# A change to a kernel

A Trainium2 kernel in Tile. Each change is traced through the code before it is run; then its result is given, and at the end why.

## The inputs

From the reference program:

~~~python
D_MODEL = 1024
BATCH = 1
SEQ = 128
DEPTH = 2
DEC_BATCH = 1
DEC_SEQ = 1024
PAST_LEN = 128
GRID_W = 64
MIX_W = 1024
GROUP_W = 256
DIFF_HEADS = 4
DIFF_QK = 32
DIFF_V = 64
DIFF_REP = 2
FNET_GROUPS = 4
FNET_CH = 64
MLA_HEADS = 4
MLA_Q_RANK = 192
MLA_KV_RANK = 128
MLA_NOPE = 64
MLA_ROPE = 32
MLA_V = 64
GQA_HEADS = 4
GQA_KV_HEADS = 2
GQA_DIM = 64
GQA_REP = GQA_HEADS // GQA_KV_HEADS
D_FF = 4 * D_MODEL
N_MOD = 6
Q_BLOCK = 128
ROPE_THETA = 10000.0
EPS = 1e-6
DIFF_SCALE = DIFF_QK ** -0.5
MLA_SCALE = (MLA_NOPE + MLA_ROPE) ** -0.5
GQA_SCALE = GQA_DIM ** -0.5
SPLITS = (DIFF_HEADS * 2 * DIFF_QK, DIFF_HEADS * 2 * DIFF_QK, DIFF_HEADS * DIFF_V,
          FNET_GROUPS * FNET_CH, MLA_Q_RANK, MLA_KV_RANK, MLA_ROPE,
          GQA_HEADS * GQA_DIM, GQA_KV_HEADS * GQA_DIM, GQA_KV_HEADS * GQA_DIM)
IN_W = 1888
kernel_name = "hybrid_diffusion_parallel_groups_step"
~~~

The reference program's inputs, by name, type and shape:

~~~text
x_prompt: float32 [1, 128, 1024]
x_sample: float32 [1, 1024, 1024]
cache_diff_k: float32 [1, 2, 128, 4, 64]
cache_diff_v: float32 [1, 2, 128, 4, 64]
cache_mla_ckv: float32 [1, 2, 128, 128]
cache_mla_krope: float32 [1, 2, 128, 32]
cache_gqa_k: float32 [1, 2, 128, 2, 64]
cache_gqa_v: float32 [1, 2, 128, 2, 64]
c: float32 [1, 1024]
c_ctx: float32 [1024]
norm_mix_g: float32 [2, 1024]
norm_mlp_g: float32 [2, 1024]
ada_w: float32 [2, 1024, 6144]
ada_b: float32 [2, 6144]
w_in: float32 [2, 1024, 1888]
diff_lambda: float32 [2, 4, 32]
diff_subln_g: float32 [2, 64]
mla_q_norm_g: float32 [2, 192]
mla_w_uq: float32 [2, 192, 384]
mla_kv_norm_g: float32 [2, 128]
mla_w_ukv: float32 [2, 128, 512]
gqa_q_norm_g: float32 [2, 64]
gqa_k_norm_g: float32 [2, 64]
w_out: float32 [2, 1024, 1024]
mlp_w1: float32 [2, 1024, 4096]
mlp_w2: float32 [2, 4096, 1024]
final_norm_g: float32 [1024]
~~~

## The kernel

This version passes the check below. Parts that the changes do not touch are left out, as marked.

~~~python
# ... lines 1 to 6 stand in the diff
from concourse import bass_isa, mybir
from concourse._compat import with_exitstack
from concourse.masks import make_identity
F32 = mybir.dt.float32
F32R = mybir.dt.float32r
F16 = mybir.dt.float16
I32 = mybir.dt.int32
AF = mybir.ActivationFunctionType
# ... lines 15 to 18 left out
D = 1024
KT = 8
NL = 1024
NC = 128
NT = NL + NC
NK = NT + NC
NB = 3
TB = 384
# ... lines 27 to 39 left out
MAPS = (0, 1, 2, 3, 4, 5, 6, 7, 8, 10, 9, 11, 12, 13, 14, 15)
LEAD = 10
ORDER_Y = (2, 3, 0, 1, 6, 7, 4, 5)
XN = 1
T_ST = 4
B_ST = (2, 1)
WL_DVE = (1, 1, 1)
XL_DVE = (0, 1, 2, 3)
# ... lines 48 to 53 stand in the diff
IN_AT = 3
M_IN = 0
W_MIN = 10
ORDER = 'dcvu'
P_SQ = 2
P_NORM = 1
NL_DVE = (1, 3, 5, 7)
SQ_DVE = ()
# ... lines 62 to 66 left out
D_EP = 1
# ... lines 68 to 73 left out
class Buf:
    def __init__(self, t, f, page, lo, n):
        self.t, self.f, self.page, self.lo, self.n = t, f, page, lo, n
    def __getitem__(self, k):
        return self.t[k]
class Arena:
    UNIT = 384
    def __init__(self, pool, n):
        self.pool, self.n = pool, 0
        self.tiles = [None] * n
        self.kind = [None] * n
        self.since = [[0, 0, 0] for _ in range(n)]
# ... lines 86 to 89 left out
    def find(self, n, kind):
# ... lines 91 to 113 left out
    def get(self, shape, dt):
# ... lines 115 to 117 left out
        i, lo = self.find(n, dt == F32R)
# ... lines 119 to 148 left out
        self.bufs, self.h, self.l, self.hf, self.lf = bufs, h, l, hf, lf
WAIT = "wait"
PACE = "pace"
def run(*gens):
    live = [[g, n, 0] for g, n in gens]
    while live:
        live.sort(key=lambda e: e[2] / e[1])
        paced = False
        for e in live:
            try:
                r = next(e[0])
# ... lines 160 to 163 left out
            if r not in (WAIT, PACE):
# ... lines 165 to 169 left out
class Kern:
    def __init__(self, ctx, tc, I, O):
        self.tc, self.nc, self.I, self.O = tc, tc.nc, I, O
        self.const = ctx.enter_context(tc.tile_pool(name="const", bufs=1))
        sl = ctx.enter_context(tc.tile_pool(name="slots", bufs=1))
        self.small = ctx.enter_context(tc.tile_pool(name="small", bufs=4))
        self.psA = ctx.enter_context(tc.tile_pool(name="psA", bufs=2, space=PSUM))
        self.phase = ctx.enter_context(ExitStack())
        self.split_now = None
        dram = ctx.enter_context(tc.tile_pool(name="dram", bufs=1, space=DRAM))
        self.sb = Arena(sl, NPG)
        self.x_dram = dram.tile([D, NT], F32, name="x_dram")
        self.y_dram = dram.tile([KT, 128, NT], F32, name="y_dram")
        self.spill(dram)
        self.c_dram = dram.tile([2, D], F32, name="c_dram")
        self.n = 0
        self.cnt = 0
        self.nx = 0
        self.wpair = True
        self.todo = deque()
        self.pend = deque()
        self.late = []
        self.ready = set()
# ... lines 193 to 198 stand in the diff
        return self.sb.get(shape, dt)
    def w(self, shape, dt=F32):
        return self.sb.get(shape, dt)
    def pair(self, p=128, w=TB):
        if False:
            t = self.w([p, 2, w], F32R)
            return Pair((t,), t[:, 0, :], t[:, 1, :], t.f[:, 0, :], t.f[:, 1, :])
        a, b = self.q([p, w], F32R), self.q([p, w], F32R)
        return Pair((a, b), a.t, b.t, a.f, b.f)
    def free(self, *bufs):
        for b in bufs:
            if isinstance(b, Pair):
                self.free(*b.bufs)
            else:
                self.sb.put(b)
    def sm(self, shape, tag, dt=F32, bufs=None):
        self.n += 1
        return self.small.tile(shape, dt, tag=tag, name=f"{tag}_{self.n}", bufs=bufs)
    def ps(self, which):
        self.n += 1
        p = self.psA if which == "A" else self.pools[which]
        shape = {"B": [128, 2, 512], "X": [128, 256], "Y": [128, 256]}.get(which, [128, 512])
        return p.tile(shape, F32, tag=f"ps{which}", name=f"ps{which}_{self.n}")
    def bank(self):
        return self.ps("D")
    def banks(self, **pools):
# ... lines 225 to 229 left out
        for nm, n in pools.items():
            self.n += 1
            self.pools[nm] = self.phase.enter_context(self.tc.tile_pool(name=f"ps{nm}{self.n}", bufs=n, space=PSUM))
    def dma(self, out, in_):
        self.nc.sync.dma_start(out=out, in_=in_)
    def mm(self, out, lhsT, rhs, start, stop, skip=False):
        self.nc.tensor.matmul(out, lhsT=lhsT, rhs=rhs, start=start, stop=stop, skip_group_check=skip)
    def mm3(self, out, ah, al, bh, bl, start, stop):
        self.mm(out, ah, bh, start, False)
        self.mm(out, ah, bl, False, False)
        self.mm(out, al, bh, False, stop)
    def sub(self, eng, out, a, b):
        eng.tensor_tensor(out, a, b, ALU.subtract)
    def acopy(self, out, in_):
        self.nc.scalar.activation(out, in_, AF.Copy)
    def rstd(self, ss, n, inv_d):
        for y in self.rstd_steps(ss, n, inv_d, False):
            pass
        return y
    def rstd_steps(self, ss, n, inv_d, bits):
        nc = self.nc
        v = self.sm([128, n], "rv")
        for a, b, w in (inv_d if isinstance(inv_d, list) else [(0, n, inv_d)]):
            nc.vector.tensor_scalar(v[:, a:b], ss[:, a:b], w, EPS, op0=ALU.mult, op1=ALU.add)
        yield
        y = self.sm([128, n], "ry")
        if bits:
            g = self.sm([128, n], "rg", I32)
            nc.vector.tensor_scalar(g, v.bitcast(I32), 1, None, op0=ALU.arith_shift_right)
            yield
            nc.vector.tensor_scalar(y.bitcast(I32), g, -1, 0x5F3759DF, op0=ALU.mult, op1=ALU.add)
        else:
            g = self.sm([128, n], "rs")
# ... lines 263 to 265 left out
        nc.vector.tensor_scalar(v, v, -0.5, None, op0=ALU.mult)
        for _ in range(3 if bits else 1):
            yield
            w = self.sm([128, n], "rw")
            nc.vector.tensor_tensor(w, y, y, ALU.mult)
            yield
            nc.vector.tensor_tensor(w, w, v, ALU.mult)
            yield
            o = self.sm([128, n], "ro")
            nc.vector.scalar_tensor_tensor(o, w, 1.5, y, op0=ALU.add, op1=ALU.mult)
            y = o
# ... lines 277 to 282 stand in the diff
        make_identity(nc, self.ident)
        self.ones = cp.tile([128, 1], F32, name="ones")
        nc.vector.memset(self.ones, 1.0)
        cvec = self.q([16, 128])
        self.dma(cvec.t, I["cvec"])
        self.cols = cp.tile([128, 2, 32], F32, name="cols")
        self.dma(self.cols, I["cols"].rearrange("l p c -> p l c"))
# ... lines 290 to 294 left out
        nc.scalar.activation(e.t, cvec.t, AF.Exp, scale=-1.0)
        nc.vector.tensor_scalar(e.t, e.t, 1.0, None, op0=ALU.add)
        r = self.q([16, 128])
        nc.vector.reciprocal(r.t, e.t)
        nc.vector.tensor_tensor(r.t, r.t, cvec.t, ALU.mult)
        self.dma(self.c_dram[:].rearrange("s (k c) -> (s k) c", c=128), r.t)
        self.csil = cp.tile([128, 2, KT], F32, name="csil")
        p = self.ps("A")
        self.mm(p[:, 0:16], r.t, self.ident[0:16, 0:16], True, True)
        nc.vector.tensor_copy(self.csil, p[:, 0:16].rearrange("p (s k) -> p s k", s=2))
        pr = self.q([1, 2, 2, 32])
        nc.vector.tensor_tensor(pr.t, lam[:, :, 0:4:2, :], lam[:, :, 1:4:2, :], ALU.mult)
        ls = self.sm([1, 2, 2], "lam1", bufs=1)
        nc.vector.reduce_sum(ls, pr.t, axis=AX.X)
        le = self.sm([1, 2, 2], "lam2", bufs=1)
        nc.scalar.activation(le, ls, AF.Exp)
        nl = self.sm([1, 2], "lam3", bufs=1)
        nc.vector.tensor_tensor(nl, le[:, :, 1], le[:, :, 0], ALU.subtract)
        for l in range(DEPTH):
            li = 0.8 - 0.6 * math.exp(-0.3 * l)
            nc.vector.tensor_scalar(nl[:, l:l + 1], nl[:, l:l + 1], -li, None, op0=ALU.add)
        ones_r = self.sm([1, 128], "lam4", bufs=1)
        nc.vector.memset(ones_r, 1.0)
        p = self.ps("A")
        self.mm(p[:, 0:2], ones_r, nl, True, True)
# ... lines 320 to 330 left out
        self.mods = cp.tile([128, 2, 48, 2], F32, name="mods")
        nc.vector.memset(self.mods, 0.0)
        self.gs = cp.tile([128, 2, 2, 8, 2], F32, name="gs")
# ... lines 334 to 337 left out
    def mod_tiles(self, l, js, small=False, ahead=2, wait=False):
        nc = self.nc
        while wait and (self.done_o < NB or l and (l - 1, 5, 7) not in self.ready):
# ... lines 341 to 351 left out
        pend = deque()
        pos = 0
        while pos < len(fts) or pend:
# ... lines 355 to 360 left out
            for s in range(2):
                for i, (a, b) in enumerate(cuts):
                    acc = part[:, s, i:i + 1] if small else self.mods[:, l, ft, s:s + 1]
# ... lines 364 to 372 left out
    def mod_end(self, l, js, ks=range(KT)):
        nc = self.nc
        k0, n = ks[0], len(ks)
        for j in js:
# ... lines 377 to 380 left out
            if j in (1, 4):
                i = j // 3
                g = self.cols[:, l, 8 * i + k0:8 * i + k0 + n].unsqueeze(2).to_broadcast([128, n, 2])
                o = self.gs[:, l, i, k0:k0 + n]
                nc.vector.tensor_scalar(o, m, 1.0, None, op0=ALU.add)
                nc.vector.tensor_tensor(o, o, g, ALU.mult)
    def mod_first(self):
        nc = self.nc
        for half in range(2):
            acc = [self.bank() for _ in range(2)]
            for j in range(2):
                for g in range(4):
                    w = self.stage(self.I["ada_0"][half, j, g], [128, 2, 512])
                    for i in range(2):
                        k = 2 * g + i
                        self.mm(acc[j][0:2, :], self.csil[:, :, k], w[:, i, :], k == 0, k == KT - 1)
                    self.free(w)
                    yield
            p = self.ps("A")
            r = [self.w([2, 512]) for _ in range(2)]
            self.acopy(r[0].t, acc[0][0:2, :])
            nc.vector.tensor_copy(r[1].t, acc[1][0:2, :])
            for j in range(2):
                for i in range(4):
                    c = 8 * j + 2 * i
                    self.mm(p[:, c:c + 2], r[j][:, 128 * i:128 * i + 128], self.ident[0:2, 0:2], True, True)
            m = self.mods[:, 0, 0:16, :].rearrange("p (j k) s -> p j k s", j=2)[:, :, 4 * half:4 * half + 4, :]
# ... lines 408 to 410 left out
            yield
    def load_x(self, src, b):
        out = []
        for k in range(KT):
            x = self.q([128, TB])
            self.dma(x.t, src[128 * k:128 * k + 128, TB * b:TB * b + TB])
            out.append(x)
# ... lines 418 to 427 stand in the diff
    def norm_scale(self, b):
# ... lines 429 to 447 stand in the diff
        pb = yield from self.norm_scale(b)
        if own:
            for v in x:
                nc.vector.tensor_tensor(v.t, v.t, pb[:, 0:TB], ALU.mult)
        yield
        for k in range(KT):
            if own:
# ... lines 455 to 471 stand in the diff
        s = self.t(shape)
        self.dma(s.t, src)
        return s
    def split(self, s, shape, eng=None):
        nc = self.nc
        h = self.t(shape, F32R)
        self.acopy(h.t, s.t)
        lo = self.t(shape, F32R)
        self.sub(eng or nc.gpsimd, lo.t, s.t, h.f)
        self.free(s)
        return h, lo
    def pull(self, n=1):
        for _ in range(n):
            for g in list(self.todo)[:LIVE]:
                try:
                    next(g)
                except StopIteration:
                    self.todo.remove(g)
    def drain(self):
        while self.todo:
            self.pull()
            yield
    def qk_weights(self, l):
        while len(self.wqk) < 4:
            m = (0, 2, 1, 3)[len(self.wqk)]
            s = self.stage(self.I["w_qk"][l, m], [128, KT, 128])
            self.wqk.append(self.split(s, [128, KT, 128], self.nc.vector if l == 0 else None))
            yield
    def inproj(self, l, h, st, lead):
        nc, I = self.nc, self.I
        while l and self.done_m < IN_AT:
            yield WAIT
        self.sb.lim = LIM1
        for _ in self.qk_weights(l):
# ... lines 506 to 514 left out
        def splits(ss, n, i):
            jobs = list(zip(ss, (3, 3, 2), WL_DVE))
            return [self.split(s, [128, w, n], self.nc.vector if v else None) for s, w, v in (jobs[1:] if i else jobs[:1])]
        for b in range(NB):
            while len(h[b]) < KT:
                yield WAIT
            for i, m in enumerate((0, 2, 1, 3)):
                if (b, i) == B_ST:
                    nxt = stages(groups[0][0])
                if (b, i) == (2, 3):
                    first = splits(nxt, I[groups[0][0]].shape[-1], 0)
# ... lines 526 to 544 left out
        for gi, (nm, ev) in enumerate(groups):
# ... lines 546 to 552 left out
            for t in range(9):
                b, j = divmod(t, 3)
                if gi + 1 < len(groups):
                    if t == T_ST:
                        nxt = stages(groups[gi + 1][0])
                    if t == 8:
                        first = splits(nxt, I[groups[gi + 1][0]].shape[-1], 0)
# ... lines 560 to 583 left out
        pt = self.ps("A")
# ... lines 585 to 589 left out
    def ev_d(self, l, t, p, st):
# ... lines 591 to 596 left out
        ss = self.sm([128, 3, 2], "ssd")
# ... lines 598 to 604 left out
        for _ in range(Y_OUT):
# ... lines 606 to 616 left out
    def ev_c(self, l, t, p, st):
# ... lines 618 to 622 left out
        ss = self.sm([128, 2], "ss")
# ... lines 624 to 633 left out
        for _ in range(Y_OUT):
# ... lines 635 to 674 left out
        p = self.ps("A")
# ... lines 676 to 691 left out
        for _ in range(Y_ROT):
# ... lines 693 to 703 left out
        for _ in range(Y_ROT):
# ... lines 705 to 773 left out
    def prep_v(self, l, st):
        nc, I = self.nc, self.I
# ... lines 776 to 789 left out
        for c, v in enumerate(vs):
            src = v.rearrange("p (h d) -> p h d", h=6)
            self.vsplit(src[:, 0:4, :], sc[:, 0:4], st["vd"][c // 2][:, c % 2], 4)
            yield
            self.vsplit(src[:, 4:6, :], sc[:, 4:6], st["vg"][c // 5][:, c % 5], 2)
            yield
        self.free(cv, *st["v"])
    def split_q(self, src, w, eng=None):
        nc = self.nc
        h = self.q([128, w], F32R)
        self.acopy(h.t, src)
        lo = self.q([128, w], F32R)
        self.sub(eng or nc.vector, lo.t, src, h.f)
        return h, lo
    def fnet_ctx(self, l, st, os):
        nc, I = self.nc, self.I
        ch = st["ch"] = []
        for i in range(2):
            s = self.q([128, 128])
            self.dma(s.t, I["dft64"][i])
            ch.append(self.split_q(s.t, 128))
# ... lines 811 to 813 left out
        th, tl = self.split_q(s.t, 256)
        uh, ul = self.split_q(st["u"][2][:, 0, :], 256)
        yield
        for m in range(2):
            c = slice(128 * m, 128 * m + 128)
            pa = self.ps("A")
            self.mm3(pa[:, 0:256], uh[:, c], ul[:, c], th.t, tl.t, True, True)
            vh, vl = self.split_q(pa[:, 0:256], 256)
            yield
            yield
            pc = self.ps("A")
            self.mm3(pc[:, 0:256], ch[1][0].t, ch[1][1].t, vh.t, vl.t, True, True)
            d = self.q([128, 128])
            self.acopy(d.t, pc[:, 128:256])
            pb = self.ps("A")
            self.mm3(pb[:, 0:256], ch[0][0].t, ch[0][1].t, vh.t, vl.t, True, True)
            nc.vector.tensor_tensor(os[m][2][:, 256:384], pb[:, 0:128], d.t, ALU.subtract)
# ... lines 831 to 868 stand in the diff
            sb = self.t([128, 512])
            self.acopy(sb.t, pb)
            nc.vector.tensor_copy(o[0][:, 0:1], pa[:, 0:1])
            nc.vector.tensor_copy(o[1][:, 128:129], pc[:, 0:1])
            for d, k0, k1, op in ((o[0][:, 1:384], 1, 384, ALU.subtract), (o[1][:, 0:128], 384, 512, ALU.subtract),
                                  (o[1][:, 129:384][:, ::-1], 257, 512, ALU.add), (o[2][:, 0:256][:, ::-1], 1, 257, ALU.add)):
# ... lines 875 to 883 stand in the diff
        self.dma(self.y_dram[k, :, TB * b:TB * b + TB], o.t)
        self.free(o)
    def mla_w(self, l, st):
        nc, I = self.nc, self.I
        s = self.t([128, 2, 384])
        self.dma(s[:, 0, :], I["mla_w_uq"][l, 0:128, :])
        self.dma(s[0:64, 1, :], I["mla_w_uq"][l, 128:192, :])
        h, lo = self.t([128, 2, 384], F32R), self.t([128, 2, 384], F32R)
        for i, p in ((0, 128), (1, 64)):
            self.acopy(h[0:p, i, :], s[0:p, i, :])
            self.sub(nc.gpsimd, lo[0:p, i, :], s[0:p, i, :], h.f[0:p, i, :])
        self.free(s)
        st["wuq"] = (h, lo)
        st["ckv"] = []
        yield
        s = self.stage(I["mla_w_ukv"][l], [128, 512])
        st["wukv"] = self.split(s, [128, 512])
# ... lines 901 to 909 left out
        self.wr_mla(self.mk, 2, x, slice(0, 128), slice(NL, NT))
        self.free(s, x)
        yield
        yield from self.mla_k(st, st["cc"], 128, ((0, 128, NL),))
    def psplit(self, p, n):
        x = self.pair()
        self.acopy(x.h[:, 0:n], p[:, 0:n])
        self.sub(self.nc.vector, x.l[:, 0:n], p[:, 0:n], x.hf[:, 0:n])
# ... lines 918 to 921 left out
            p = self.ps("A")
# ... lines 923 to 935 left out
        for _ in range(Y_ROT):
# ... lines 937 to 955 left out
            p = self.ps("A")
# ... lines 957 to 978 left out
        p = self.ps("A")
# ... lines 980 to 1004 left out
    def stack(self, l, i, st):
        if i < 8:
            M = self.stack_diff(i, st)
            M["kind"] = 0
            M["acc"] = "X"
            M["epi"] = self.epi_diff(l, M, i, st)
        elif i < 12:
            M = self.stack_gqa(i, st)
            M["acc"] = "Y"
            h = (0, 2, 1, 3)[i - 8]
            M["kind"] = 1
            M["epi"] = self.epi_plain(M, h, 6 + h // 2, st)
        else:
            M = self.stack_mla(i - 12, st)
            M["acc"] = "Y"
            M["kind"] = 2
            M["epi"] = self.epi_plain(M, i - 12, 4 + (i - 12) // 2, st)
        return M
# ... lines 1023 to 1034 left out
    def stack_gqa(self, i, st):
# ... lines 1036 to 1049 left out
        M = {"max": (ar, ap, ka, oa), "scale": S_GQA,
# ... lines 1051 to 1060 left out
    def stack_mla(self, h, st):
# ... lines 1062 to 1070 left out
        M = {"max": (qr[0:96], qp[0:96], kk[0:96], own[0:96]), "mrow": (96, (qr, 8), (qp, 9)), "scale": S_MLA,
             "v": lambda c: st["vm"][c // 2][:, c % 2, h, :], "un": lambda: st["unm"][:, h:h + 1]}
        def late():
            ql, pl, kl, ol = part(1)
# ... lines 1075 to 1078 left out
    def smax(self, M):
# ... lines 1080 to 1082 left out
        mm = self.sm([128, 9], "mm", bufs=3)
        for t in range(8):
# ... lines 1085 to 1087 left out
            for i in range(2):
                p = self.ps("A")
                self.mm(p[:, 0:TB], qr[:, c], kk[:, TB * i:TB * i + TB], True, True)
                nc.vector.reduce_max(mx[:, t, i:i + 1], p[:, 0:TB], axis=AX.X)
                yield
            p = self.ps("A")
            self.mm(p[:, 0:256], qp[:, c], kk[:, 896:1152], True, True)
            self.mm(p[:, 256:512], qr[:, c], kk[:, 768:1024], True, True)
            nc.vector.reduce_max(mx[:, t, 2:3], p[:, 128:512], axis=AX.X)
            yield
        p = self.ps("A")
        self.mm(p[:, 0:128], qp[:, NL:NT], own[:, 0:128], True, True)
        nc.vector.reduce_max(mm[:, 8:9], p[:, 0:128], axis=AX.X)
        nc.vector.reduce_max(mm[:, 0:8], mx, axis=AX.X)
        p = self.ps("A")
        self.mm(p[0:9, 0:128], mm, self.ident, True, True)
        mr = self.sm([9, 128], "mr", F32R, bufs=3)
        nc.vector.tensor_scalar(mr, p[0:9, 0:128], -1.0, LN16 / M["scale"], op0=ALU.mult, op1=ALU.add)
# ... lines 1106 to 1109 left out
    def stav(self, M):
        nc = self.nc
        epi = M["epi"]
        np_ = len(M["pass"])
        acc = {}
        def scores(pieces):
            p = self.ps("B")
            n = 512 * len(pieces)
            src = p[:].rearrange("p a b -> p (a b)")[:, 0:n]
            for x, (b, c) in enumerate(pieces):
                for i, (qr, qp, kk, own, K) in enumerate(M["pass"]):
                    if b == 2:
                        self.mm(p[:, 0, 0:256], own[0:K, 0:128], qp[0:K, 896:1152], i == 0, i == np_ - 1)
                    else:
                        self.mm(p[:, x, :], kk[0:K, 128 * c:128 * c + 128],
                                (qr if c < 8 else qp)[0:K, 512 * b:512 * b + 512], i == 0, i == np_ - 1)
            if pieces[0][0] == 2:
# ... lines 1127 to 1138 stand in the diff
                low(nc.gpsimd)
            return pp
        def av(pieces, pp):
            for x, (b, c) in enumerate(pieces):
                first = b not in acc
                if first:
# ... lines 1145 to 1166 stand in the diff
            yield
        self.free(*M["free"])
    def nj(self, b):
        return 4 if b < 2 else 1
    def defer(self, n, f):
        self.late.append([n, f])
    def tick(self):
        for e in self.late:
            e[0] -= 1
        due = [e for e in self.late if e[0] <= 0]
        self.late = [e for e in self.late if e[0] > 0]
        for _, f in due:
            f()
# ... lines 1180 to 1186 stand in the diff
        r = self.sm([128, n], "er")
        nc.vector.reciprocal(r, o[:, 0:129 * n - 128:129] if n > 1 else o[:, 0:1])
        m = min(n, 3)
        o3 = o[:, 0:129 * m].rearrange("p (j c) -> p j c", j=m)
        d3 = dst[:, 0:m]
        nc.vector.reduce_sum(d3, o3[:, :, 1:129].rearrange("p j (t c) -> p j c t", t=2), axis=AX.X)
        nc.vector.scalar_tensor_tensor(d3, d3, un, r[:, 0:m].unsqueeze(2).to_broadcast([128, m, 64]), op0=ALU.mult,
                                       op1=ALU.mult)
        if n > 3:
# ... lines 1196 to 1201 stand in the diff
        for j in range(self.nj(b)):
            nc.tensor.transpose(pt[:, 128 * j:128 * j + 128], src[:, j, :], self.ident)
        self.free(src)
        if k == ORDER_Y[-1]:
            lo = 512 * b
            for t in range(NB):
                c0, c1 = max(lo, TB * t), min(lo + n, TB * t + TB)
                if c0 < c1:
                    if t not in self.ylast:
                        self.ylast[t] = self.pair()
                    x = self.ylast[t]
                    d = slice(c0 - TB * t, c1 - TB * t)
                    self.acopy(x.h[:, d], pt[:, c0 - lo:c1 - lo])
                    self.sub(nc.vector, x.l[:, d], pt[:, c0 - lo:c1 - lo], x.hf[:, d])
            return
        o = self.q([128, n])
        if g is None:
            self.acopy(o.t, pt[:, 0:n])
        elif Y_DVE:
            nc.vector.tensor_scalar(o.t, pt[:, 0:n], g, None, op0=ALU.mult)
        else:
            nc.scalar.activation(o.t, pt[:, 0:n], AF.Identity, scale=g)
        self.dma(self.y_dram[k, :, 512 * b:512 * b + n], o.t)
        self.free(o)
    def epi_plain(self, M, h, k, st):
        def epi(b, o):
            if h % 2 == 0:
                st["yp", k, b] = self.q([128, self.nj(b), 128])
            yp = st["yp", k, b]
            self.epi_norm(yp[:, :, 64 * (h % 2):64 * (h % 2) + 64], o, M["un"]())
            if h % 2 == 1:
                self.defer(D_YO, lambda: self.y_out(yp, k, b))
        return epi
    def epi_diff(self, l, M, i, st):
        nc = self.nc
        h, mp = divmod(i, 2)
        def epi(b, o):
            n = self.nj(b)
            if i % 4 == 0:
                st.setdefault("yp", {})[b] = self.q([128, n, 128])
                if b == 0:
                    st["dv"] = self.sm([128, 9, 2], "dv", bufs=1)
            yp = st["yp"][b]
            dst = yp[:, :, 64 * (h % 2):64 * (h % 2) + 64]
            if mp == 0:
                self.epi_norm(dst, o, M["un"]())
            else:
                s = self.q([128, n, 64])
                self.epi_norm(s.t, o, st["unl"][:, h:h + 1])
                nc.vector.tensor_tensor(dst, dst, s.t, ALU.add)
                nc.vector.tensor_tensor(s.t, dst, dst, ALU.mult)
                nc.vector.reduce_sum(st["dv"][:, 4 * b:4 * b + n, h % 2], s.t, axis=AX.X)
                self.free(s)
            if i % 4 == 3 and b == 2:
                steps = self.rstd_steps(st["dv"].rearrange("p a b -> p (a b)"), 18, 1.0 / 64, True)
                yps = [st["yp"][bb] for bb in range(NB)]
                def scale(bb, w):
                    m = self.nj(bb)
                    w3 = w.rearrange("p (a b) -> p a b", b=2)[:, 4 * bb:4 * bb + m]
                    v4 = yps[bb].t.rearrange("p j (c d) -> p j c d", c=2)
                    nc.vector.tensor_tensor(v4, v4, w3.unsqueeze(3).to_broadcast([128, m, 2, 64]), ALU.mult)
                    self.defer(D_YO, lambda: self.y_out(yps[bb], i // 4, bb, self.gsub[:, l:l + 1]))
                def step():
                    w = next(steps)
                    if w is None:
                        self.defer(1, step)
                    else:
                        for bb in range(NB):
                            self.defer(1 + D_SC * bb, lambda bb=bb: scale(bb, w))
                step()
        return epi
    def attention(self, l, st, Ms, side, out):
        nm = len(MAPS)
        def steps(i, n):
            if i < nm:
# ... lines 1277 to 1283 stand in the diff
                self.begin(l, i + 2, st, Ms)
            yield from steps(i + 1, 26)
            yield from steps(i + 2, SMX[MAPS[i] // 4])
        def mods(n):
            for _ in range(n):
                next(side, None)
                yield
        for i in range(nm):
            n = (25 if i + 1 < nm else 0) - (Ms[i + 1]["done"] if i + 1 < nm else 0) + (SMX[MAPS[i] // 4] if i + 2 < nm else 0)
            run((self.stav(Ms[i]), 20), (beside(i), max(n, 1)), (mods(MODS[i]), MODS[i] + 1), (out if i == nm - 1 else iter(()), 14))
        self.settle(0)
        while self.late:
            self.tick()
        self.free(*st["vd"], *st["vg"], *st["vm"])
    def begin(self, l, i, st, Ms):
        M = Ms[i] = self.stack(l, MAPS[i], st)
        M["gen"], M["done"] = self.smax(M), 0
    def y_pairs(self, y, b):
        ys = [self.q([128, TB]) for _ in ORDER_Y[:-1]]
# ... lines 1303 to 1306 left out
        for k, s in zip(ORDER_Y, ys):
            p = self.pair()
            self.nc.vector.tensor_copy(p.h, s.t)
            self.sub(self.nc.vector, p.l, s.t, p.hf)
# ... lines 1311 to 1313 left out
    def out_begin(self, l, C):
        C["y"], C["w"] = {}, {}
        C["stg"] = {0: self.stage(self.I["w_out"][l, 0], [128, KT, 128])}
        yield
        yield from self.y_pairs(C["y"], 0)
        C["w"][0] = self.split(C["stg"].pop(0), [128, KT, 128], self.nc.vector)
        C["stg"][1] = self.stage(self.I["w_out"][l, 1], [128, KT, 128])
        yield
    def outproj(self, l, x, C):
        nc, I = self.nc, self.I
# ... lines 1324 to 1328 left out
        for k in range(KT):
            x.append(self.t([128, NT]))
            self.dma(x[k].t, xsrc[128 * k:128 * k + 128, :])
        for b in range(NB):
            y[ORDER_Y[-1], b] = self.ylast.pop(b)
        while (l, 2, 7) not in self.ready:
            yield WAIT
        def unit(m, b):
            wh, wl = ws[m]
            p = self.bank()
            for i, k in enumerate(ORDER_Y):
                v = y[k, b]
                self.mm3(p[:, 0:TB], wh[:, k, :], wl[:, k, :], v.h, v.l, i == 0, i == KT - 1)
# ... lines 1342 to 1344 left out
        for m in range(KT):
            if m and m + 1 < KT:
                stg[m + 1] = self.stage(I["w_out"][l, m + 1], [128, KT, 128])
            if m:
                ws[m] = self.split(stg.pop(m), [128, KT, 128], nc.vector if m == 1 else None)
            if m not in tail:
# ... lines 1351 to 1353 left out
                self.free(*ws.pop(m))
# ... lines 1355 to 1357 left out
                if m == KT - 1:
                    self.done_o = b + 1
                yield
            for k in range(KT):
                self.free(y[k, b])
        for m in tail:
            self.free(*ws.pop(m))
# ... lines 1365 to 1372 stand in the diff
        W1, W2, S1, S2, A = {}, {}, {}, {}, {}
        def up(f, b):
            wh, wl = W1[f]
            p = self.ps("A")
            for k in range(KT):
                v = h[b][k]
                self.mm3(p[:, 0:TB], wh[:, k, :], wl[:, k, :], v.h, v.l, k == 0, k == KT - 1)
            r = self.q([128, TB])
            nc.scalar.activation(r.t, p[:, 0:TB], AF.Relu)
            a = self.pair()
            nc.scalar.activation(a.h, r.t, AF.Square)
            nc.vector.tensor_tensor(r.t, r.t, r.t, ALU.mult)
            self.sub(nc.vector, a.l, r.t, a.hf)
            self.free(r)
            A[f, b] = a
        def down(c, b):
            while (l, 5, 7) not in self.ready:
                yield WAIT
            fs = range(G * c, G * c + G)
            for m in range(KT):
                p = self.bank()
                cc = slice(128 * m, 128 * m + 128)
                for f in fs:
                    wh, wl = W2[f]
                    a = A[f, b]
                    self.mm3(p[:, 0:TB], wh[:, cc], wl[:, cc], a.h, a.l, f == fs[0], f == fs[-1])
# ... lines 1399 to 1403 left out
            for f in fs:
                self.free(A.pop((f, b)))
                if b == NB - 1 and c >= nch - TAIL_M:
                    self.free(*W2.pop(f))
# ... lines 1408 to 1420 left out
        gs = range(G)
# ... lines 1422 to 1470 left out
    def final(self, x):
        nc = self.nc
        for b in range(NB):
# ... lines 1474 to 1476 left out
            pb = yield from self.norm_scale(b)
# ... lines 1478 to 1515 left out
        self.banks(D=6)
# ... lines 1517 to 1522 left out
        for i, _ in enumerate(self.mod_first()):
# ... lines 1524 to 1561 left out
    def leading(self, l, st, Ms):
        for i, n in ((0, 26), (1, LEAD)):
            self.begin(l, i, st, Ms)
            yield
            for _ in range(n):
                next(Ms[i]["gen"], None)
# ... lines 1568 to 1570 left out
def kernel_body(ctx: ExitStack, tc: tile.TileContext, I, O):
    k = Kern(ctx, tc, I, O)
    k.build()
    return k
def _consts():
    import numpy as np
    f = np.float32
    out = {}
    n = np.arange(NL)
    row, col = (n // 64).astype(f), (n % 64).astype(f)
    for d, nm in ((32, "rope32"), (64, "rope64")):
        a = d // 2
        inv = (np.float32(10000.0) ** (-np.arange(0, a, 2, dtype=f) / f(a))).astype(f)
        cos = np.zeros((128, NL), f)
        sin = np.zeros((128, NL), f)
        psw = np.zeros((128, 128), f)
        m = 128 // d
        for r in range(128):
            i = r // m
            pos = row if i < a else col
            j = i % a
            ang = (pos * inv[j % (a // 2)]).astype(f)
            cos[r], sin[r] = np.cos(ang), np.sin(ang)
            if j < a // 2:
                psw[r + m * a // 2, r] = -1.0
            else:
# ... lines 1597 to 1610 stand in the diff
    c = np.arange(64)
    ang = 2.0 * np.pi * ((c[:, None] * c[None]) % 64) / 64
    z = np.zeros((2, 128, 128))
    for i, m in enumerate((np.cos(ang), np.sin(ang))):
        z[i, 0:64, 0:64] = m
        z[i, 64:128, 64:128] = m
    out["dft64"] = z.astype(f)
    return out
def _arrays(i):
    import numpy as np
# ... lines 1621 to 1623 left out
    x = np.concatenate([i["x_sample"][0], i["x_prompt"][0]], 0)
    a["x"] = x.T
    a["cvec"] = np.concatenate([i["c"][0], i["c_ctx"]]).reshape(16, 128)
    cols = np.ones((L, 128, 32), f)
    for l in range(L):
        cols[l, :, 0:8] = i["norm_mix_g"][l].reshape(8, 128).T
        cols[l, :, 8:16] = i["norm_mlp_g"][l].reshape(8, 128).T
        cols[l, :, 16:24] = i["final_norm_g"].reshape(8, 128).T
        cols[l, :, 24] = np.concatenate([i["diff_subln_g"][l]] * 2)
# ... lines 1633 to 1638 left out
    a["ada_0"] = i["ada_w"][0][:, 0:2 * D].reshape(4, 2, 128, 2, 2, 512).transpose(4, 3, 0, 2, 1, 5)
    a["ada_w"] = i["ada_w"].transpose(0, 2, 1).reshape(L, 48, 128, D)
    a["ada_b"] = i["ada_b"].reshape(L, 48, 128).transpose(0, 2, 1)
    a["diff_lambda"] = i["diff_lambda"]
    w = i["w_in"].reshape(L, KT, 128, 1888).transpose(0, 2, 1, 3)
    a["w_qk"] = w[:, :, :, 0:512].reshape(L, 128, KT, 4, 4, 32).transpose(0, 3, 1, 2, 5, 4).reshape(L, 4, 128, KT, 128)
    a["w_u"] = w[:, :, :, 768:1024]
    heads = [1376 + 64 * n for n in (0, 2, 1, 3)] + [1632, 1696]
    d = np.stack([w[:, :, :, n:n + 64] for n in heads], 3).reshape(L, 128, KT, 3, 2, 64)
# ... lines 1648 to 1672 left out
def kernel(**inputs):
# ... lines 1674 to 1678 left out
    I = {k: nc.dram_tensor(f"in_{k}", v.shape, F32, kind="ExternalInput").ap() for k, v in arrays.items()}
# ... lines 1680 to 1696 left out
~~~

## The check

Each version is built for the chip and then run in the instruction-level simulator with its race detector on. The run must end, and the outputs must be finite and agree with the reference within bounds. A version can fail by a data race, a semaphore race, a deadlock, NaN or inf, wrong values, a read of memory that it has not written, or a refusal by the build. The simulator fills memory that was never written with NaN and refuses most reads of bytes that still belong to an earlier tile. Tile gives a tile its slot at its first write; tiles of one tag take their slots in the order in which the code first writes them, while other ready work may be reordered; a deadlock over slots is found when the kernel is built.

## Change 1, to the kernel above

~~~diff
--- before.py
+++ after.py
@@ -1,6 +1,6 @@
 import math
 from collections import deque
-from contextlib import ExitStack
+from contextlib import ExitStack, nullcontext
 from itertools import islice, product
 import concourse.bass as bass
 import concourse.tile as tile
@@ -48,6 +48,18 @@
 MODS = (0, 0, 0, 0, 0, 0, 0, 0, 0, 0, 0, 2, 4, 4, 4, 4)
 W_MOD = 9000
 TAIL = 3
+NS_PRI = 0
+NH_PRI = 0
+EP_PRI = 0
+CP_PRI = 0
+AV_PRI = 0
+SM_PRI = 0
+YO_PRI = 60
+RE_PRI = 60
+EX_PRI = 0
+SC_PRI = (60, 0, 0)
+LO_PRI = 0
+SQ_PRI = 0
 F_NRM = 5
 F_W = 7
 TAIL_M = 2
@@ -193,6 +205,8 @@
         self.ylast = {}
         self.acc = {}
         self.wqk = []
+    def pri(self, n):
+        return self.tc.high_priority(offset=n) if n else nullcontext()
     def q(self, shape, dt=F32):
         return self.sb.get(shape, dt)
     def t(self, shape, dt=F32):
@@ -277,6 +291,9 @@
         yield y
     def segs(self, b):
         return [(0, TB, 0)] if b < 2 else [(0, 256, 0), (256, TB, 1)]
+    def early(self, n, f, *a):
+        with self.pri(n):
+            return f(*a)
     def setup(self):
         nc, I, cp = self.nc, self.I, self.const
         self.ident = cp.tile([128, 128], F32, name="ident")
@@ -418,10 +435,12 @@
         return out
     def sq_add(self, b, x, eng):
         q = self.q([128, TB])
-        self.nc.scalar.activation(q.t, x, AF.Square)
+        with self.pri(SQ_PRI):
+            self.nc.scalar.activation(q.t, x, AF.Square)
         if b in self.acc:
             acc = self.acc[b]
-            eng.tensor_tensor(acc.t, acc.t, q.t, ALU.add)
+            with self.pri(SQ_PRI):
+                eng.tensor_tensor(acc.t, acc.t, q.t, ALU.add)
             self.free(q)
         else:
             self.acc[b] = q
@@ -429,19 +448,21 @@
         nc = self.nc
         for _ in range(P_SQ):
             yield PACE
-        acc = self.acc.pop(b)
-        p = self.ps("A")
-        for j in range(3):
-            self.mm(p[:, j:j + 1], acc[:, 128 * j:128 * j + 128], self.ones, True, True)
-        self.free(acc)
-        ss = self.sm([128, 3], "ss")
-        nc.vector.tensor_copy(ss, p[:, 0:3])
-        r = self.rstd(ss, 3, 1.0 / D)
+        with self.pri(NS_PRI):
+            acc = self.acc.pop(b)
+            p = self.ps("A")
+            for j in range(3):
+                self.mm(p[:, j:j + 1], acc[:, 128 * j:128 * j + 128], self.ones, True, True)
+            self.free(acc)
+            ss = self.sm([128, 3], "ss")
+            nc.vector.tensor_copy(ss, p[:, 0:3])
+            r = self.rstd(ss, 3, 1.0 / D)
         for _ in range(P_NORM):
             yield PACE
-        pb = self.ps("A")
-        for j in range(3):
-            self.mm(pb[:, 128 * j:128 * j + 128], r[:, j:j + 1].to_broadcast([128, 128]), self.ident, True, True)
+        with self.pri(NS_PRI):
+            pb = self.ps("A")
+            for j in range(3):
+                self.mm(pb[:, 128 * j:128 * j + 128], r[:, j:j + 1].to_broadcast([128, 128]), self.ident, True, True)
         return pb
     def norm_h(self, l, i, x, b, h, own=False):
         nc = self.nc
@@ -455,17 +476,19 @@
                 t = x[k]
             else:
                 t = self.q([128, TB])
-                nc.vector.tensor_tensor(t.t, x[k], pb[:, 0:TB], ALU.mult)
+                with self.pri(NH_PRI):
+                    nc.vector.tensor_tensor(t.t, x[k], pb[:, 0:TB], ALU.mult)
             while not {(l, 3 * i, k), (l, 3 * i + 1, k)} <= self.ready:
                 yield WAIT
-            for c0, c1, s in self.segs(b):
-                nc.scalar.activation(t[:, c0:c1], t[:, c0:c1], AF.Identity,
-                                     scale=self.gs[:, l, i, k, s:s + 1],
-                                     bias=self.mods[:, l, 24 * i + k, s:s + 1])
-            p = self.pair()
-            nc.vector.tensor_copy(p.h, t.t)
-            self.sub(nc.vector if k in NL_DVE else nc.gpsimd, p.l, t.t, p.hf)
-            self.free(t)
+            with self.pri(NH_PRI):
+                for c0, c1, s in self.segs(b):
+                    nc.scalar.activation(t[:, c0:c1], t[:, c0:c1], AF.Identity,
+                                         scale=self.gs[:, l, i, k, s:s + 1],
+                                         bias=self.mods[:, l, 24 * i + k, s:s + 1])
+                p = self.pair()
+                nc.vector.tensor_copy(p.h, t.t)
+                self.sub(nc.vector if k in NL_DVE else nc.gpsimd, p.l, t.t, p.hf)
+                self.free(t)
             h.append(p)
             yield
     def stage(self, src, shape):
@@ -831,38 +854,63 @@
             self.free(vh, vl, d)
             yield
         self.free(s, th, tl, uh, ul)
+        st["ctx"] = True
     def fnet(self, l, st, os):
         nc, I = self.nc, self.I
-        u = st["u"]
-        tab = [self.stage(I["dft_lat"][0], [128, 1024])]
-        acc = [self.bank() for _ in range(4)]
-        for t in range(8):
-            if t + 1 < 8:
-                tab.append(self.stage(I["dft_lat"][t + 1], [128, 1024]))
-            th, tl = self.split(tab.pop(0), [128, 1024])
-            uh, ul = self.split_q(u[t // 4][:, t % 4, :], 256)
+        u0, u1 = st["u"][0:2]
+        odd = self.t([128, 4, 256])
+        nc.vector.tensor_tensor(odd.t, u0.t, u1.t, ALU.subtract)
+        tab = [self.stage(I["dft_lat"][0], [128, 2, 512])]
+        both = self.t([128, 4, 256])
+        nc.gpsimd.tensor_tensor(both.t, u0.t, u1.t, ALU.add)
+        oh, ol = self.split(odd, [128, 4, 256], nc.vector)
+        accs = [[self.bank() for _ in range(2)] for _ in range(2)]
+        yield
+        even = self.t([128, 2, 2, 256])
+        nc.vector.tensor_tensor(even[:, 0], both[:, 0:2], both[:, 2:4], ALU.add)
+        nc.vector.tensor_tensor(even[:, 1], both[:, 0:2], both[:, 2:4], ALU.subtract)
+        self.free(both)
+        for i in range(3):
+            if i < 2:
+                tab.append(self.stage(I["dft_lat"][i + 1], [128, 2, 512]))
+            th, tl = self.split(tab.pop(0), [128, 2, 512])
+            if i == 1:
+                eh, el = self.split(even, [128, 2, 2, 256], nc.vector)
             for m in range(2):
                 c = slice(128 * m, 128 * m + 128)
-                for n in range(2):
-                    f = slice(512 * n, 512 * n + 512)
-                    self.mm3(acc[2 * m + n], uh[:, c], ul[:, c], th[:, f], tl[:, f], t == 0, t == 7)
-            self.free(th, tl, uh, ul)
-            yield
+                for x in range(2):
+                    if i < 2:
+                        self.mm3(accs[m][0], oh[:, 2 * i + x, c], ol[:, 2 * i + x, c], th[:, x, :], tl[:, x, :],
+                                 i + x == 0, i + x == 2)
+                    else:
+                        for y in range(2):
+                            f = slice(256 * y, 256 * y + 256)
+                            self.mm3(accs[m][1][:, 256 * x:256 * x + 256], eh[:, x, y, c], el[:, x, y, c], th[:, x, f],
+                                     tl[:, x, f], y == 0, y == 1)
+            self.free(th, tl)
+            yield
+        self.free(oh, ol, eh, el)
         ch = st["ch"]
-        parts = {}
+        parts = []
+        while "ctx" not in st:
+            yield WAIT
         for m in range(2):
-            for n in range(2):
-                h = self.t([128, 512], F32R)
-                self.acopy(h.t, acc[2 * m + n])
-                lo = self.t([128, 512], F32R)
-                self.sub(nc.vector, lo.t, acc[2 * m + n], h.f)
-                parts[m, n] = (h, lo)
+            h, lo = self.t([128, 2, 512], F32R), self.t([128, 2, 512], F32R)
+            d = accs[m][0].rearrange("p (t j) -> p t j", t=2)
+            self.acopy(h[:, :, 1::2], d)
+            self.sub(nc.vector, lo[:, :, 1::2], d, h.f[:, :, 1::2])
+            d = accs[m][1].rearrange("p (c t j) -> p c t j", c=2, t=2)
+            even_k = [v.rearrange("p t (j c) -> p c t j", c=4)[:, 0::2] for v in (h.t, lo.t, h.f)]
+            self.acopy(even_k[0], d)
+            self.sub(nc.vector, even_k[1], d, even_k[2])
+            parts.append((h, lo))
         yield
         for m in range(2):
             pa, pb = self.bank(), self.bank()
-            (ah, al), (bh, bl) = parts[m, 0], parts[m, 1]
-            self.mm3(pa, ch[0][0].t, ch[0][1].t, ah.t, al.t, True, True)
-            self.mm3(pb, ch[1][0].t, ch[1][1].t, bh.t, bl.t, True, True)
+            h, lo = parts[m]
+            ah, bh, al, bl = h[:, 0, :], h[:, 1, :], lo[:, 0, :], lo[:, 1, :]
+            self.mm3(pa, ch[0][0].t, ch[0][1].t, ah, al, True, True)
+            self.mm3(pb, ch[1][0].t, ch[1][1].t, bh, bl, True, True)
             pc = self.ps("A")
             self.mm3(pc[:, 0:2], ch[0][0].t, ch[0][1].t, bh[:, 0:2], bl[:, 0:2], True, True)
             o = os[m]
@@ -875,9 +923,9 @@
                 nc.vector.tensor_tensor(d, pa[:, k0:k1], sb[:, k0:k1], op)
             for b in range(NB):
                 self.put_y(2 + m, b, o[b])
-            self.free(sb, ah, al, bh, bl)
-            yield
-        self.free(*u)
+            self.free(sb, h, lo)
+            yield
+        self.free(*st["u"])
         for p in ch:
             self.free(*p)
     def put_y(self, k, b, o):
@@ -1127,12 +1175,15 @@
                 src, n = p[:, 0, 128:256], 128
             e = self.w([128, 1024])
             pp = self.w([128, 2, 1024], F16)
-            nc.scalar.activation(e[:, 0:n], src, AF.Exp, scale=M["scale"])
+            with self.pri(EX_PRI):
+                nc.scalar.activation(e[:, 0:n], src, AF.Exp, scale=M["scale"])
             self.cnt += 1
             def low(eng):
-                self.sub(eng, pp[:, 1, 0:n], e[:, 0:n], pp[:, 0, 0:n])
+                with self.pri(LO_PRI):
+                    self.sub(eng, pp[:, 1, 0:n], e[:, 0:n], pp[:, 0, 0:n])
                 self.free(e)
-            nc.scalar.activation(pp[:, 0, 0:n], e[:, 0:n], AF.Copy)
+            with self.pri(CP_PRI):
+                nc.scalar.activation(pp[:, 0, 0:n], e[:, 0:n], AF.Copy)
             if self.cnt % PL_N in PL_DVE:
                 self.defer(D_LOW, lambda: low(nc.vector))
             else:
@@ -1145,22 +1196,26 @@
                     acc[b] = self.ps("C")
                 o, v, n = acc[b], M["v"](c), self.nj(b)
                 end = c == (8, 7, 9)[b]
-                for j in range(n):
+                start, order = first, ((3, 0, 1, 2) if n > 1 else (0,))
+                for j in order:
                     h, lo = (pp[:, i, 512 * x + 128 * j:512 * x + 128 * j + 128] for i in range(2))
                     k = 129 * j
-                    if j < 3:
-                        self.mm(o[:, k:k + 129], h, v, first and j == 0, False, skip=True)
-                    else:
-                        self.mm(o[:, k:k + 65], h, v[:, 0:65], False, False, skip=True)
-                        self.mm(o[:, k + 1:k + 65], h, v[:, 65:129], False, False, skip=True)
-                    self.mm(o[:, k:k + 65], lo, v[:, 0:65], False, end and j == n - 1, skip=True)
+                    jobs = [(k, k + 129, h, v[:, 0:129])]
+                    if j == 3:
+                        jobs = [(k, k + 65, h, v[:, 0:65]), (k + 1, k + 65, h, v[:, 65:129])]
+                    jobs.insert(0 if j == order[-1] else len(jobs), (k, k + 65, lo, v[:, 0:65]))
+                    for k0, k1, a, w in jobs:
+                        last = end and j == order[-1] and a is h
+                        self.mm(o[:, k0:k1], a, w, start, last, skip=True)
+                        start = False
                 if end:
-                    self.defer(D_EP, lambda b=b, o=o: epi(b, o)) if D_EP else epi(b, o)
+                    self.defer(D_EP, lambda b=b, o=o: self.early(EP_PRI, epi, b, o))
             self.free(pp)
         def pair(b, c):
             return [(b, c), (b, c + 1)]
         for pieces in [*(pair(0, c) for c in (0, 2, 4, 6)), [(0, 8), (1, 8)], *(pair(1, c) for c in (0, 2, 4, 6)), [(2, 9)]]:
-            self.pend.append((av, pieces, scores(pieces)))
+            with self.pri(SC_PRI[M["kind"]]):
+                self.pend.append((av, pieces, scores(pieces)))
             self.tick()
             yield
             self.settle(LAG[M["kind"]])
@@ -1180,7 +1235,8 @@
     def settle(self, n):
         while len(self.pend) > n:
             f, *a = self.pend.popleft()
-            f(*a)
+            with self.pri(AV_PRI):
+                f(*a)
     def epi_norm(self, dst, o, un):
         nc = self.nc
         n = dst.shape[1]
@@ -1196,6 +1252,9 @@
             nc.vector.scalar_tensor_tensor(dst[:, 3], o[:, 388:452], un, r[:, 3:4].to_broadcast([128, 64]), op0=ALU.mult,
                                            op1=ALU.mult)
     def y_out(self, src, k, b, g=None):
+        with self.pri(YO_PRI):
+            self.y_out_(src, k, b, g)
+    def y_out_(self, src, k, b, g):
         nc = self.nc
         n = 128 * self.nj(b)
         pt = self.ps("A")
@@ -1277,7 +1336,7 @@
                 M = Ms[i]
                 while M["done"] < n:
                     M["done"] += 1
-                    next(M["gen"], None)
+                    self.early(SM_PRI, next, M["gen"], None)
                     yield
         def beside(i):
             if i + 2 < nm:
@@ -1365,8 +1424,9 @@
     def resid(self, l, j, m, b, p, x):
         for c0, c1, s in self.segs(b):
             xs = x[m][:, TB * b + c0:TB * b + c1]
-            self.nc.vector.scalar_tensor_tensor(xs, p[:, c0:c1], self.mods[:, l, 8 * j + m, s:s + 1], xs,
-                                                op0=ALU.mult, op1=ALU.add)
+            with self.pri(RE_PRI):
+                self.nc.vector.scalar_tensor_tensor(xs, p[:, c0:c1], self.mods[:, l, 8 * j + m, s:s + 1], xs,
+                                                    op0=ALU.mult, op1=ALU.add)
     def mlp(self, l, h, x, pre):
         nc, I = self.nc, self.I
         G = 2
@@ -1597,14 +1657,15 @@
                 psw[r - m * a // 2, r] = 1.0
         out[nm] = np.stack([cos, sin])
         out["psw32" if d == 32 else "psw64"] = psw
-    t = np.arange(NL)[:, None]
-    k = np.arange(512)[None]
-    ang = 2.0 * np.pi * ((t * k) % NL) / NL
-    tab = np.zeros((NL, 1024))
-    tab[:, 0:512] = np.cos(ang)
-    tab[:, 512:1024] = np.sin(ang)
-    tab[:, 512] = np.cos(np.pi * np.arange(NL))
-    out["dft_lat"] = (tab / 256.0).astype(f).reshape(8, 128, 1024)
+    def waves(t, k):
+        ang = 2.0 * np.pi * ((t[:, None] * k[None]) % NL) / NL
+        return np.concatenate([np.cos(ang), np.sin(ang)], 1) / 256.0
+    odd = waves(np.arange(512), np.arange(1, 512, 2))
+    even = [waves(np.arange(256), np.arange(k, 512, 4)) for k in (0, 2)]
+    even[0][:, 128] = np.cos(np.pi * np.arange(256)) / 256.0
+    odd = odd.reshape(2, 2, 128, 512).transpose(0, 2, 1, 3)
+    even = np.stack(even).reshape(2, 2, 128, 256).transpose(2, 0, 1, 3).reshape(1, 128, 2, 512)
+    out["dft_lat"] = np.concatenate([odd, even]).astype(f)
     t = np.arange(NC)[:, None]
     ang = 2.0 * np.pi * ((t * t.T) % NC) / NC
     out["dft_ctx"] = (np.concatenate([np.cos(ang), np.sin(ang)], 1) / np.sqrt(NC * 64.0)).astype(f)
~~~

### Trace

1. The diff, hunk by hunk:
- Imports gain `nullcontext`. Twelve `*_PRI` constants appear, of which `YO_PRI`, `RE_PRI` and `SC_PRI[0]` are 60 and the rest 0.
- `pri` and `early` are helpers. `sq_add`, `norm_scale` and `norm_h` get wrappers.
- `fnet_ctx` sets `st["ctx"]`. `fnet` is rewritten: folded inputs, three tables, four D banks, strided evacuation.
- `stav` gets wrappers. `av` changes the order of column groups to (3,0,1,2), the start and stop flags, and the place of the `lo` product.
- `settle`, `y_out`, the side step of `smax` and `resid` get wrappers.
- `dft_lat` becomes [3,128,2,512].

2. Wrappers with 0. `pri(0)` gives `nullcontext()`, so these wrappers by themselves change nothing in `norm_scale`, `norm_h`, `sq_add`, exp, copy and low. Does a `with` span a `yield`? In `norm_h` the `while ... yield WAIT` stands outside. In `norm_scale` the PACE yields stand before and between the two blocks, and `self.rstd` runs its generator to the end inside one block. None spans a yield.

3. Wrappers with 60: `y_out_`, `resid`, and the scores of kind 0. Can a raised priority turn a data order around? Scores write psB, `e` and `pp`, and `av` reads `pp`; those are tile dependencies and priority does not remove them. Can it invert slots? `y_out_` takes a psA tile, which other code also takes, but tiles of one tag are first written in code order. `resid` takes no new tile. Its reads of `p` and its write of `xs` stay tracked. `low` deferred by `self.defer` runs from `tick`, outside the block, which is harmless. `self.early(SM_PRI, next, M["gen"], None)` calls `next(gen, None)` as before. `D_EP` is 1, so dropping the `else` branch changes nothing.

4. `av` for n=4, first trip. `start = first = True`, j=3, k=387. Jobs are h on 387:452, h with `v[:,65:129]` on 388:452, then lo on 387:452. The first carries start and clears the written bits of the whole 2 KiB bank; its 65 columns are overwritten. The second and third add. `start` is now False. j=0 writes 0:129 with bits clear, so it overwrites, then lo adds on 0:65. j=1 writes 129:258 the same way. For j=2, `order[-1]`, lo goes first: 258:323 is overwritten, then h on 258:387 adds on 258:323 and overwrites 323:387. By the Trainium skill's PSUM page, a matmul without `first_mm` adds where the bit is set and overwrites where clear, column by column, so all four groups are right. No later start falls in that bank during the group.

5. Middle and last trips. A later chunk has `first` False, so all 12 or so products accumulate. At `end`, `last` is set for j=2 and `a is h`; the tuple holds the same object, so the flag lands on the final product. For b=2, n=1, `order` is (0,): lo on 0:65 with start, then h on 0:129 without it: 0:65 adds, 65:129 overwrites. Correct. The piece list [(0,8),(1,8)] ends b=0 and opens b=1 in another C tile; `start` is set again per piece. The stop flag leaves data unchanged on the chip.

6. `fnet` algebra. u0 holds tokens 0..511 and u1 512..1023, as the old `u[t // 4][:, t % 4, :]` shows. A shift by 512 multiplies wave k by (-1)^k: odd k needs u0-u1, even k needs u0+u1. A further shift by 256 multiplies by +1 for k=0 mod 4 and -1 for k=2 mod 4. `even[:, 0]` is the sum and `even[:, 1]` the difference, of blocks 0:2 and 2:4. This agrees with the two tables `for k in (0, 2)`.

7. Table layout. Odd: 512×512, reshaped (2,2,128,512) as [i,x,p,col], transposed to [i,p,x,col]; the product pairs `oh[:, 2*i+x]` with `th[:, x, :]`, tokens 128·(2i+x)+p on both sides. Even: (class,y,128,256) transposed to (p,class,y,col), then [128,2,512]; `th[:, x, 256*y:...]` is class x, block y. It pairs with `eh[:, x, y, c]`. Odd column count: `arange(1,512,2)` is 256 cosines and 256 sines, total 512; even is 128+128.

8. Column for k=512. Old code put cos(πt) at column 512, the sine of k=0. New: `even[0][:, 128]`, first sine column of class 0, cos(πt)/256 over 256 tokens. 512 is 0 mod 4, and the fold by 256 keeps its sign. Correct.

9. Flags and banks. Odd: start at i+x=0, only (0,0); stop at i+x=2, only (1,1) within i<2. Even bank: x=0 starts at y=0 and ends at y=1 before x=1 starts. The x=1 start clears bits across the bank, but x=0 is finished and its data stays. Outputs are 512 columns or 256 columns, each within a bank. Four D banks are held, as before.

10. Evacuation. `h[:, :, 1::2]` has [128,2,256], source (t,j)=(2,256), giving k=2j+1. `even_k` views 512 as (128,4), takes c=0,2, shape [128,2,2,128]; source (c,t,j)=(2,2,128), giving k=4j+c with c=0,2. Columns 1,3,..511 and 0,4,.. and 2,6,.. cover all 512 twice (t=0,1). Is anything unwritten when the matmul reads `h[:, 0, :]`? No. Each VectorE subtract of the evacuation has one PSUM input and one SBUF input; GpSimd's add is SBUF only. Three free dims per pattern.

11. Lifetimes. `both` is freed after its two readers are written. `split` frees `odd` and `even`. `eh, el` are made at i=1, read at i=2 and freed after the loop. `tab` gets indices 1 and 2, three in all.

12. `while "ctx" not in st: yield WAIT`. Could it spin for ever? `fnet` was already dependent on `fnet_ctx` for `ch` and for `os[m][2][:, 256:384]`, which `put_y(2+m, 2, ...)` ships. The flag is set at the end of `fnet_ctx`, which itself waits on nothing printed from `fnet`. Who drives both is in omitted lines.

13. Space. Large blocks at the i=1 split are `oh, ol, even→eh, el, th, tl, tab`, about 8 of 4 KiB, against roughly 4 before; `parts` keeps the same total. `find` and `NPG` are left out, so the total cannot be formed. It remains the open risk, as does the earlier read of u1, whose writers are in omitted lines.

14. Forecast: the bit logic of `av` closes through the start on column 387 and the additive order at j=2. The decimated transform closes by index and sign. The riskiest new access is the strided evacuation into `h` and `lo`, closed by `[:, 0::2]` with `1::2` covering all columns. What remains is arena space and the driver of the two generators, neither shown to fail. A pass is expected.

Verdict before the run: it passes the check (chance of passing: 79 in 100).

### Result

The version passed the check.

## Why change 1 passed

A near version read memory that it had not written, or went out of bounds:

~~~text
RuntimeError: Attempt to read data for sbuf tensor pg10_197_3152 (id: 348) accessed memory that's potentially conflicting with
  - pg10_73_411 (line 120, id: 99)
~~~

From that version to this one:

~~~diff
--- before.py
+++ after.py
@@ -855,4 +855,5 @@
             yield
         self.free(s, th, tl, uh, ul)
+        st["ctx"] = True
     def fnet(self, l, st, os):
         nc, I = self.nc, self.I
@@ -892,4 +893,6 @@
         ch = st["ch"]
         parts = []
+        while "ctx" not in st:
+            yield WAIT
         for m in range(2):
             h, lo = self.t([128, 2, 512], F32R), self.t([128, 2, 512], F32R)
~~~

The weak place is the handover between two generators. `fnet_ctx` writes `os[m][2][:, 256:384]`, and `fnet` fills the other columns and ships the buffer through `self.put_y(2 + m, b, o[b])`. Tile orders a read only after writes already emitted, so the Python order of the two generators has to be right.

The old `fnet` yielded eight times in its table loop and once more before its first `put_y`, nine in all. The new one without the wait yields once, three times in the loop, and once after `parts`: five. The printed lines of `fnet_ctx` hold three yields before the write of `os[0][2]` and six before that of `os[1][2]`; lines 811 to 813 are left out and may hold more. By this count the lead falls from six yields to two for m=0, and from four (ten against six) to none for m=1 (six against six).

`while "ctx" not in st: yield WAIT`, with `st["ctx"] = True` after both writes, restores the order whatever the pacing. Without those lines the near version failed on a read of `pg10_197_3152`, bytes conflicting with `pg10_73_411`. Likely this was the `put_y` DMA reading 128 columns that were still an earlier tile's; the message does not name the instruction. The rule comes from the check: most reads of bytes that still belong to an earlier tile are refused.

On a chip. No chip run of this version is shown, and a pass in the simulator leaves that open.

The trace in hindsight. The forecast was right. Step 12 came nearest: it named the `os[m][2][:, 256:384]` dependency and found that the flag comes at the end of `fnet_ctx`. It asked only whether the wait spins for ever, not what the shortened loop would do without it, and step 14 named the strided evacuation as riskiest instead. Step 5 is false in "all 12 or so products": j=3 has three products and the other three groups two each, so 9 per piece. Step 10's "Three free dims per pattern" holds only for the even patterns; the odd ones have two. The pass settles the doubts of steps 12 and 13 for this build: arena space suffices, the wait ends, and the read of `u1` is sound. Those two steps rested on left-out lines.

To carry over. When a generator is shortened, count its yields against the partner that writes part of a shared buffer, and look for an explicit flag that is set after the partner's last write and awaited before the first read.
